# A change to a kernel

A Trainium2 kernel in Tile. Each change is traced through the code before it is run; then its result is given, and at the end why.

## The inputs

From the reference program:

~~~python
D_MODEL = 1024
BATCH = 1
SEQ = 1024
DEPTH = 2
N_META = 16
BLOCK = 128
META_PAD = BLOCK - N_META
RMS_EPS = 1e-6
NEG_INF = -1e30
LRU_WIDTH = D_MODEL // 2
LRU_HEADS = 8
LRU_BLOCK_W = LRU_WIDTH // LRU_HEADS
CONV_W = 4
LRU_C = 8.0
ATT_HEADS = 8
ATT_KV_HEADS = 2
ATT_HEAD_DIM = 64
WINDOW = 128
ROPE_THETA = 500000.0
ROT_DIM = ATT_HEAD_DIM // 4
Q_WIDTH = ATT_HEADS * ATT_HEAD_DIM
KV_WIDTH = ATT_KV_HEADS * ATT_HEAD_DIM
AB_IN_WIDTH = 2 * LRU_WIDTH + Q_WIDTH + 2 * KV_WIDTH
AB_OUT_WIDTH = LRU_WIDTH + Q_WIDTH
SPLIT_AB = (LRU_WIDTH, 2 * LRU_WIDTH, 2 * LRU_WIDTH + Q_WIDTH, 2 * LRU_WIDTH + Q_WIDTH + KV_WIDTH)
RET_HEADS = 4
RET_QK_DIM = D_MODEL // RET_HEADS
RET_V_DIM = 2 * D_MODEL // RET_HEADS
RET_THETA = 10000.0
RET_IN_WIDTH = 6 * D_MODEL
SPLIT_RET = (D_MODEL, 2 * D_MODEL, 4 * D_MODEL)
D_FF = -(-8 * D_MODEL // (3 * 256)) * 256
kernel_name = 'hybrid_rglru_swa_retention_block'
F32 = jnp.float32
~~~

The reference program's inputs, by name, type and shape:

~~~text
x: float32 [1, 1024, 1024]
meta_tokens: float32 [16, 1024]
mix_norm_ab: float32 [1, 1024]
ab_w_in: float32 [1, 1024, 1792]
lru_conv_w: float32 [1, 4, 512]
lru_conv_b: float32 [1, 512]
lru_w_a: float32 [1, 8, 64, 64]
lru_b_a: float32 [1, 8, 64]
lru_w_i: float32 [1, 8, 64, 64]
lru_b_i: float32 [1, 8, 64]
lru_lambda: float32 [1, 512]
q_norm: float32 [1, 64]
k_norm: float32 [1, 64]
attn_sinks: float32 [1, 8]
ab_w_out: float32 [1, 1024, 1024]
mix_norm_ret: float32 [1, 1024]
ret_w_in: float32 [1, 1024, 6144]
ret_w_out: float32 [1, 2048, 1024]
ffn_norm: float32 [2, 1024]
ffn_w_gu: float32 [2, 1024, 5632]
ffn_w_down: float32 [2, 2816, 1024]
~~~

## The kernel

This version passes the check below.

~~~python
from contextlib import ExitStack
import concourse.bass as bass
import concourse.tile as tile
from concourse import mybir
from concourse._compat import with_exitstack
F32 = mybir.dt.float32
F32R = mybir.dt.float32r
AF = mybir.ActivationFunctionType
ALU = mybir.AluOpType
AX = mybir.AxisListType
PSUM = bass.MemoryType.PSUM
P = 128
D = 1024
KD = 8
NM = 16
S = 1024
T = NM + S
HN = (528, 512)
H0 = (0, 528)
CH = ((0, 0, 264), (0, 264, 528), (1, 0, 512))
CHX = ((0, 16, 528), (1, 0, 512))
FT = 22
GROUPS = ((0, 1, 2, 3), (4, 5, 6, 7), (8, 9, 10, 11), (12, 13, 14, 15), (16, 17, 18, 19), (20, 21))
EPS = 1e-6
NH = 4
LOGG = tuple(1.0 - 2.0 ** (-5.0 - h) for h in range(NH))
W = 531
PK = {}
_o = 0
for _n, _w in (("g0", 8), ("g1", 8), ("g2", 8), ("g3", 8), ("cw", 16), ("cb", 4), ("ba", 4), ("bi", 4),
               ("lam", 4), ("sink", 8)):
    PK[_n] = _o
    _o += _w
NPK = _o
CK = {}
_o = 0
for _n, _w in (("ident", 128), ("ones", 128), ("kd", 4), ("kd0", 4), ("dq", 4), ("dq2", 4)):
    CK[_n] = _o
    _o += _w
NCK = _o
C0 = {}
_o = 0
for _n, _w in (("mask", 272), ("cos", 72), ("sin", 72), ("rep", 64), ("bm", 256)):
    C0[_n] = _o
    _o += _w
NC0 = _o
def block(b):
    if b == 0:
        return 0, 0, NM
    t = NM + P * (b - 1)
    return (0, t, P) if b <= 4 else (1, t - 528, P)
@with_exitstack
def tile_hybrid(ctx: ExitStack, tc, hT, wfm, wqkv, wo0, lruw, pk, qkg, ck, c0, ret_tab, ret_m,
                wgu0, wd0, wgu1, wd1, wr, wrv, wro, out):
    nc = tc.nc
    cp = ctx.enter_context(tc.tile_pool(name="cp", bufs=1))
    stg = ctx.enter_context(tc.tile_pool(name="stg", bufs=1))
    sl = ctx.enter_context(tc.tile_pool(name="sl", bufs=50))
    pp = ctx.enter_context(tc.tile_pool(name="pp", bufs=1, space=PSUM))
    uid = [0]
    def nm(s):
        uid[0] += 1
        return f"{s}{uid[0]}"
    def slot(s, dt=F32):
        return sl.tile([P, W], dt, tag="s", name=nm(s))
    def bank(tag="ax"):
        return pp.tile([P, 512], F32, tag=tag, bufs=5 if tag == "ps" else 3, name=nm(tag))
    pkt = cp.tile([P, NPK], F32, name="pkt")
    ckt = cp.tile([P, NCK], F32, name="ckt")
    mhalf = cp.tile([P, 16], F32, name="mhalf")
    nc.vector.memset(mhalf, -0.5)
    ident = ckt[:, CK["ident"]:CK["ident"] + P]
    ones = ckt[:, CK["ones"]:CK["ones"] + P]
    def par(n, i=0, w=1):
        return pkt[:, PK[n] + i:PK[n] + i + w]
    def cst(n, i=0, w=1):
        return ckt[:, CK[n] + i:CK[n] + i + w]
    def f32(ap):
        return ap.bitcast(F32)
    def unit(src, early=True, eng=nc.vector, pool=None):
        with tc.high_priority() if early else ExitStack():
            raw = stg.tile([P, 1024], F32, tag="raw", bufs=2, name=nm("raw"))
            nc.sync.dma_start(raw, src)
            hi = (pool or stg).tile([P, 1024], F32R, tag="hi", bufs=1 if pool else 3, name=nm("hi"))
            nc.scalar.copy(hi, raw)
            lo = (pool or stg).tile([P, 1024], F32R, tag="lo", bufs=1 if pool else 3, name=nm("lo"))
            eng.tensor_tensor(out=lo, in0=raw, in1=f32(hi), op=ALU.subtract)
        return hi, lo
    def mm3(ps, terms, first=True, last=True):
        n = len(terms)
        for i, ((ah, al), (bh, bl)) in enumerate(terms):
            nc.tensor.matmul(ps, ah, bh, start=first and i == 0, stop=False)
            nc.tensor.matmul(ps, ah, bl, start=False, stop=False)
            nc.tensor.matmul(ps, al, bh, start=False, stop=last and i == n - 1)
    def wterm(u, kk, m0, mw, stride):
        a = kk * stride + m0
        return u[0][:, a:a + mw], u[1][:, a:a + mw]
    def xterm(x, a, b):
        return x[0][:, a:b], x[1][:, a:b]
    def pow_mhalf(t, np_, n):
        nc.gpsimd.tensor_tensor(out=t, in0=t, in1=mhalf[:np_, :n], op=ALU.pow)
    rcols = {}
    def split(ht, kk, hf, gname):
        n = HN[hf]
        g = par(gname, kk)
        xh = slot("xh", F32R)
        nc.scalar.activation(xh[:, :n], ht[:, :n], AF.Copy, scale=g)
        xl = slot("xl", F32R)
        nc.vector.scalar_tensor_tensor(out=xl[:, :n], in0=ht[:, :n], scalar=g, in1=f32(xh[:, :n]),
                                       op0=ALU.mult, op1=ALU.subtract)
        return xh, xl
    def square(ht, kk, hf, acc, eng=nc.gpsimd):
        n = HN[hf]
        if kk == 0:
            nc.scalar.activation(acc[:, :n], ht[:, :n], AF.Square)
        else:
            sq = slot("sq")
            nc.scalar.activation(sq[:, :n], ht[:, :n], AF.Square)
            eng.tensor_tensor(out=acc[:, :n], in0=acc[:, :n], in1=sq[:, :n], op=ALU.add)
    def split_gain(ht, kk, hf, gname, acc):
        x = split(ht, kk, hf, gname)
        square(ht, kk, hf, acc)
        return x
    def stats(acc, hf, tag):
        blocks = range(0, 5) if hf == 0 else range(5, 9)
        rc = cp.tile([P, 9], F32, tag=f"rc{hf}", bufs=2, name=nm("rc"))
        big = [b for b in blocks if b > 0]
        ps = bank()
        for b in big:
            _, c, n = block(b)
            nc.tensor.matmul(ps[:, b:b + 1], acc[:, c:c + n], ones[:, 0:1], start=True, stop=True)
        nc.vector.tensor_scalar(rc[:, big[0]:big[-1] + 1], ps[:, big[0]:big[-1] + 1], 1.0 / D, EPS,
                                op0=ALU.mult, op1=ALU.add)
        pow_mhalf(rc[:, big[0]:big[-1] + 1], P, len(big))
        if hf == 0:
            ps = bank()
            nc.tensor.matmul(ps[:NM, 0:1], acc[:, 0:NM], ones[:, 0:1], start=True, stop=True)
            nc.vector.tensor_scalar(rc[:NM, 0:1], ps[:NM, 0:1], 1.0 / D, EPS, op0=ALU.mult, op1=ALU.add)
            pow_mhalf(rc[:NM, 0:1], NM, 1)
        R = sl.tile([P, W], F32, tag="R", bufs=3, name=nm("R"))
        ps = bank()
        for j, b in enumerate(big):
            dg = stg.tile([P, P], F32, tag="dg", bufs=2, name=nm("dg"))
            nc.vector.tensor_scalar(dg, ident, rc[:, b:b + 1], None, op0=ALU.mult)
            nc.tensor.matmul(ps[:, j * P:(j + 1) * P], ones, dg, start=True, stop=True)
        o = NM if hf == 0 else 0
        nc.scalar.copy(R[:, o:o + 512], ps)
        if hf == 0:
            dg = stg.tile([P, P], F32, tag="dg", bufs=2, name=nm("dg"))
            nc.vector.tensor_scalar(dg[:NM, :NM], ident[:NM, :NM], rc[:NM, 0:1], None, op0=ALU.mult)
            ps = bank()
            nc.tensor.matmul(ps[:, :NM], ones[:NM, :], dg[:NM, :NM], start=True, stop=True)
            nc.scalar.copy(R[:, 0:NM], ps[:, :NM])
        return rc, R
    def mul(out_, a, b, eng=None):
        (eng or nc.vector).tensor_tensor(out=out_, in0=a, in1=b, op=ALU.mult)
    def to_hilo(hi, lo, src):
        nc.scalar.copy(hi, src)
        nc.vector.tensor_tensor(out=lo, in0=src, in1=f32(hi), op=ALU.subtract)
    def load_h(kk, hf, eng):
        t = slot("h")
        eng.dma_start(t[:, :HN[hf]], hT[kk, :, H0[hf]:H0[hf] + HN[hf]])
        return t
    acc = [slot("acc0"), slot("acc1")]
    xn = [[None, None] for _ in range(KD)]
    R, rc = [None, None], [None, None]
    nc.sync.dma_start(pkt, pk)
    with tc.tile_pool(name="pre", bufs=1) as pre:
        def load_x(kk, hf):
            t = pre.tile([P, HN[hf]], F32, name=f"x{kk}_{hf}")
            nc.sync.dma_start(t, hT[kk, :, H0[hf]:H0[hf] + HN[hf]])
            return t
        xin = [[load_x(0, 0)], []]
        ux = [unit(wfm[0], False)]
        xin[0] += [load_x(kk, 0) for kk in range(1, KD)]
        nc.sync.dma_start(ckt, ck)
        ux.append(unit(wfm[1], False))
        xin[1] = [load_x(kk, 1) for kk in range(KD)]
        for hf in range(2):
            for kk in range(KD):
                xn[kk][hf] = split(xin[hf][kk], kk, hf, "g0")
            for kk in range(KD):
                square(xin[hf][kk], kk, hf, acc[hf], nc.vector)
            rc[hf], R[hf] = stats(acc[hf], hf, "m0")
    def proj(u, hf, c0, c1, stride=P, m0=0):
        ps = bank("ps")
        mm3(ps[:, :c1 - c0], [(wterm(u, kk, m0, P, stride), xterm(xn[kk][hf], c0, c1)) for kk in range(KD)])
        return ps[:, :c1 - c0]
    with tc.tile_pool(name="m0", bufs=1) as mp:
        c0t = mp.tile([P, NC0], F32, name="c0t")
        nc.scalar.dma_start(c0t, c0)
        qkgt = mp.tile([P, 128], F32, name="qkgt")
        nc.scalar.dma_start(qkgt, qkg)
        wa = slot("wa")
        wi = slot("wi")
        nc.gpsimd.dma_start(wa[:, :512], lruw[0])
        nc.gpsimd.dma_start(wi[:, :512], lruw[1])
        lctx, bctx = ExitStack(), ExitStack()
        cneg = mp.tile([P, 4], F32, name="cneg")
        cpos = mp.tile([P, 4], F32, name="cpos")
        la = lctx.enter_context(tc.tile_pool(name="la", bufs=1))
        def ltemp(s):
            return la.tile([P, 528], F32, tag="lt", bufs=9, name=nm(s))
        hl = [[None, None] for _ in range(4)]
        def rnn_in(*ms):
            us, xrs = {}, []
            for m in ms:
                us[m] = ux[m] if m < 2 else unit(wfm[m])
                xr = [slot("xr0"), slot("xr1")]
                nc.gpsimd.memset(xr[0][:, 0:3], 0.0)
                xrs.append(xr)
            for part in (CH[:2], CH[2:]) if len(ms) > 1 else (CH,):
                for m, xr in zip(ms, xrs):
                    for hf, a, b in part:
                        ps = proj(us[m], hf, a, b)
                        mul(xr[hf][:, 3 + a:3 + b], ps, R[hf][:, a:b])
            for xr in xrs:
                nc.gpsimd.tensor_copy(xr[1][:, 0:3], xr[0][:, 528:531])
            return xrs
        def recur(m, xr):
            xcs, rgs, igs, avs, mus = [], [], [], [], []
            for hf in range(2):
                n = HN[hf]
                x = xr[hf]
                xc = ltemp("xc")[:, :n]
                nc.vector.tensor_scalar(xc, x[:, 0:n], par("cw", m * 4), par("cb", m), op0=ALU.mult, op1=ALU.add)
                for j in range(1, 4):
                    nc.vector.scalar_tensor_tensor(out=xc, in0=x[:, j:j + n], scalar=par("cw", m * 4 + j), in1=xc,
                                                   op0=ALU.mult, op1=ALU.add)
                rg = ltemp("rg")[:, :n]
                hl[m][hf] = slot("hl")
                ig = hl[m][hf][:, :n]
                for dst, w_, b_ in ((rg, wa, "ba"), (ig, wi, "bi")):
                    for a, b in (((0, 264), (264, 528)) if hf == 0 else ((0, 512),)):
                        ps = bank()
                        nc.tensor.matmul(ps[:, :b - a], w_[:, m * P:(m + 1) * P], xc[:, a:b], start=True, stop=True)
                        nc.scalar.activation(dst[:, a:b], ps[:, :b - a], AF.Sigmoid, bias=par(b_, m))
                mul(ig, ig, xc, nc.gpsimd)
                rgs.append(rg)
                xcs.append(xc)
                igs.append(ig)
            for hf in range(2):
                n = HN[hf]
                av = ltemp("av")[:, :n]
                nc.scalar.activation(av, rgs[hf], AF.Exp, scale=cneg[:, m:m + 1])
                nc.scalar.activation(rgs[hf], rgs[hf], AF.Tanh, scale=cpos[:, m:m + 1])
                mu = xcs[hf]
                mul(mu, av, av, nc.gpsimd)
                nc.vector.scalar_tensor_tensor(out=mu, in0=mu, scalar=1.0, in1=rgs[hf], op0=ALU.add, op1=ALU.mult)
                avs.append(av)
                mus.append(mu)
            for hf in range(2):
                n = HN[hf]
                mu, ig = mus[hf], igs[hf]
                nc.scalar.activation(mu, mu, AF.Sqrt)
                if hf == 0:
                    nc.gpsimd.memset(mu[:, 0:1], 1.0)
                mul(ig, mu, ig, nc.gpsimd)
                init = 0.0 if hf == 0 else hl[m][0][:, 527:528]
                nc.vector.tensor_tensor_scan(ig, avs[hf], ig, init, op0=ALU.mult, op1=ALU.add)
        yr = [[None, None] for _ in range(4)]
        def gate_in(m):
            u = unit(wfm[4 + m])
            ts = [ltemp("gt"), ltemp("gt")]
            for hf, a, b in CH:
                ps = proj(u, hf, a, b)
                mul(ts[hf][:, a:b], ps, R[hf][:, a:b])
            for hf in range(2):
                n = HN[hf]
                nc.scalar.activation(ts[hf][:, :n], ts[hf][:, :n], AF.Gelu_apprx_tanh)
                mul(hl[m][hf][:, :n], ts[hf][:, :n], hl[m][hf][:, :n], nc.gpsimd)
        def gate_out(m):
            for hf in range(2):
                n = HN[hf]
                yr[m][hf] = (slot("yrh", F32R), slot("yrl", F32R))
                to_hilo(yr[m][hf][0][:, :n], yr[m][hf][1][:, :n], hl[m][hf][:, :n])
        xs = rnn_in(0, 1) + rnn_in(2) + rnn_in(3)
        lam = par("lam", 0, 4)
        ev = mp.tile([P, 4], F32, name="ev")
        t0 = mp.tile([P, 4], F32, name="t0")
        t1 = mp.tile([P, 4], F32, name="t1")
        t2 = mp.tile([P, 4], F32, name="t2")
        nc.vector.memset(ev, 2.718281828459045)
        nc.vector.tensor_scalar(t0, lam, -1.0, None, op0=ALU.mult)
        nc.vector.tensor_tensor(out=t1, in0=t0, in1=lam, op=ALU.min)
        nc.gpsimd.tensor_tensor(out=t1, in0=ev, in1=t1, op=ALU.pow)
        nc.vector.tensor_scalar(t2, t1, 2.0, None, op0=ALU.add)
        nc.vector.reciprocal(t2, t2)
        mul(t1, t1, t2)
        mul(t2, t1, t1)
        nc.vector.memset(cpos, 1.0 / 17)
        for j in (15, 13, 11, 9, 7, 5, 3, 1):
            mul(cpos, cpos, t2)
            nc.vector.tensor_scalar(cpos, cpos, 1.0 / j, None, op0=ALU.add)
        mul(cpos, cpos, t1)
        nc.vector.tensor_scalar(t0, t0, 0.0, None, op0=ALU.max)
        nc.vector.scalar_tensor_tensor(out=cpos, in0=cpos, scalar=2.0, in1=t0, op0=ALU.mult, op1=ALU.add)
        nc.vector.tensor_scalar(cneg, cpos, -8.0, None, op0=ALU.mult)
        nc.vector.tensor_scalar(cpos, cpos, 8.0, None, op0=ALU.mult)
        kTh = mp.tile([P, 8, 144], F32R, name="kTh")
        kTl = mp.tile([P, 8, 144], F32R, name="kTl")
        kTf = [t.rearrange("p b c -> p (b c)") for t in (kTh, kTl)]
        vt = mp.tile([P, 9, P], F32, name="vt")
        qT = [[slot("qT") for _ in range(2)] for _ in range(4)]
        def qk_norm(ps, b, n, nh):
            qs = mp.tile([P, 256], F32, tag="qs", bufs=6, name=nm("qs"))
            w_ = nh * 64
            r = rc[block(b)[0]][:n, b:b + 1]
            nc.scalar.activation(ps[:n, 256:256 + w_], ps[:n, :w_], AF.Square, scale=r)
            nc.scalar.activation(qs[:n, :w_], ps[:n, :w_], AF.Copy, scale=r)
            ss = mp.tile([P, 4], F32, tag="ss", bufs=4, name=nm("ss"))
            nc.vector.tensor_reduce(ss[:n, :nh], ps[:n, 256:256 + w_].rearrange("p (h d) -> p h d", d=64), axis=AX.X,
                                    op=ALU.add)
            nc.vector.tensor_scalar(ss[:n, :nh], ss[:n, :nh], 1.0 / 64, EPS, op0=ALU.mult, op1=ALU.add)
            pow_mhalf(ss[:n, :nh], n, nh)
            return qs, ss
        def qk_rope(b, n, nh, goff, qs, ss):
            q3 = qs[:n, :nh * 64].rearrange("p (h d) -> p h d", d=64)
            mul(q3, q3, ss[:n, :nh].unsqueeze(2).to_broadcast([n, nh, 64]))
            mul(q3, q3, qkgt[:n, goff:goff + 64].unsqueeze(1).to_broadcast([n, nh, 64]))
            c = c0t[:n, C0["cos"] + 8 * b:C0["cos"] + 8 * b + 8].unsqueeze(1).to_broadcast([n, nh, 8])
            s = c0t[:n, C0["sin"] + 8 * b:C0["sin"] + 8 * b + 8].unsqueeze(1).to_broadcast([n, nh, 8])
            rt = mp.tile([P, 4, 32], F32, tag="rt", bufs=2, name=nm("rt"))
            x1, x2 = q3[:, :, 0:8], q3[:, :, 8:16]
            mul(rt[:n, :nh, 0:8], x1, c)
            mul(rt[:n, :nh, 8:16], x2, s)
            mul(rt[:n, :nh, 16:24], x2, c)
            mul(rt[:n, :nh, 24:32], x1, s)
            nc.vector.tensor_tensor(out=x1, in0=rt[:n, :nh, 0:8], in1=rt[:n, :nh, 8:16], op=ALU.subtract)
            nc.vector.tensor_tensor(out=x2, in0=rt[:n, :nh, 16:24], in1=rt[:n, :nh, 24:32], op=ALU.add)
        def qk_transpose(grp, b, qs):
            hf, c, n = block(b)
            pt = bank()
            if grp == 2:
                nc.tensor.transpose(pt[:, :n], qs[:n, 0:P], ident[:n, :n])
                if b == 0:
                    to_hilo(kTh[:, :, 0:NM], kTl[:, :, 0:NM], pt[:, :NM].unsqueeze(1).to_broadcast([P, 8, NM]))
                else:
                    to_hilo(kTh[:, b - 1, NM:144], kTl[:, b - 1, NM:144], pt[:, :P])
            else:
                for j in range(2):
                    nc.tensor.transpose(pt[:, j * P:j * P + n], qs[:n, j * P:(j + 1) * P], ident[:n, :n])
                    nc.scalar.copy(qT[2 * grp + j][hf][:, c:c + n], pt[:, j * P:j * P + n])
        todo = []
        def qk_step(flush):
            if todo and (len(todo) > 1 or flush):
                k = -1 if flush else -2
                grp, b, n, qs, ss, done = todo[k]
                if not done:
                    qk_rope(b, n, 2 if grp == 2 else 4, 64 if grp == 2 else 0, qs, ss)
                    todo[k] = (grp, b, n, qs, ss, True)
            while todo and (len(todo) > 4 or flush):
                grp, b, n, qs, ss, _ = todo.pop(0)
                qk_transpose(grp, b, qs)
        recur(0, xs[0])
        for grp in (2, 0, 1):
            us = [unit(wqkv[grp, i], pool=mp if i else None) for i in range(2)]
            for b in range(9):
                hf, c, n = block(b)
                ps = bank("ps")
                mm3(ps[:n, :256], [(xterm(xn[kk][hf], c, c + n), wterm(us[kk // 4], kk % 4, 0, 256, 256))
                                   for kk in range(KD)])
                if grp == 2:
                    nc.scalar.activation(vt[:n, b, :], ps[:n, 128:256], AF.Copy, scale=rc[hf][:n, b:b + 1])
                todo.append((grp, b, n) + qk_norm(ps, b, n, 2 if grp == 2 else 4) + (False,))
                qk_step(False)
            m = (1, 2, 3)[(2, 0, 1).index(grp)]
            recur(m, xs[m])
        qk_step(True)
        for m in range(4):
            gate_in(m)
        for m in range(4):
            gate_out(m)
        lctx.close()
        bp = bctx.enter_context(tc.tile_pool(name="bp", bufs=1))
        nsk = mp.tile([P, 8], F32, name="nsk")
        nc.vector.tensor_scalar(nsk, par("sink", 0, 8), -1.0, None, op0=ALU.mult)
        vmb = []
        for g in range(2):
            ps = bank()
            nc.tensor.matmul(ps[:64, :64], c0t[:NM, C0["rep"]:C0["rep"] + 64], vt[:NM, 0, g * 64:(g + 1) * 64],
                             start=True, stop=True)
            v_ = mp.tile([64, 256], F32, name=f"vmb{g}")
            mul(v_.rearrange("p (h d) -> p h d", d=64), ps[:64, :64].unsqueeze(1).to_broadcast([64, 4, 64]),
                c0t[:64, C0["bm"]:C0["bm"] + 256].rearrange("p (h d) -> p h d", d=64))
            vmb.append(v_)
        ya = [[(slot("yah", F32R), slot("yal", F32R)) for _ in range(2)] for _ in range(4)]
        mask = c0t[:, C0["mask"]:C0["mask"] + 272]
        class Blk:
            pass
        def start_block(b):
            k = Blk()
            k.b = b
            k.hf, k.c, k.n = block(b)
            if b == 0:
                k.w0, k.w1, k.mk = 0, NM, mask[:NM, 144:160]
            elif b == 1:
                k.w0, k.w1, k.mk = 0, 144, mask[:, 128:272]
            else:
                k.w0 = (b - 2) * 144 + NM
                k.w1, k.mk = k.w0 + 272, mask
            k.segs = [0, 144] if b >= 2 else ([16] if b == 1 else [])
            k.mo = 128 if b >= 2 else 0
            k.den = bp.tile([P, 8], F32, tag="den", bufs=3, name=nm("den"))
            k.nmx = bp.tile([P, 8], F32, tag="nmx", bufs=3, name=nm("nmx"))
            k.p, k.sb, k.pm, k.pmT = {}, {}, {}, {}
            return k
        def queries(k):
            k.q = [bp.tile([P, 4, P], F32R, tag=t, bufs=2, name=nm(t)) for t in ("qh", "ql")]
            for i in range(4):
                s = qT[i][k.hf][:, k.c:k.c + k.n]
                nc.scalar.copy(k.q[0][:, i, :k.n], s)
                nc.gpsimd.tensor_tensor(out=k.q[1][:, i, :k.n], in0=s, in1=f32(k.q[0][:, i, :k.n]), op=ALU.subtract)
        def scores(k, g):
            n, wn = k.n, k.w1 - k.w0
            wm = 272 if k.b else wn
            gs = slice(g * 64, (g + 1) * 64)
            k.p[g] = bp.tile([P, 4, 272], F32, tag="p", bufs=3, name=nm("p"))
            for i in range(4):
                hd = g * 4 + i
                ps = bank("ps")
                mm3(ps[:n, :wm], [((k.q[0][gs, i, :n], k.q[1][gs, i, :n]), (kTf[0][gs, k.w0:k.w0 + wm],
                                                                           kTf[1][gs, k.w0:k.w0 + wm]))])
                sn = bp.tile([P, 272], F32, tag="sn", bufs=3, name=nm("sn"))
                nc.vector.tensor_tensor_reduce(sn[:n, :wn], ps[:n, :wn], k.mk, -0.125, nsk[:n, hd:hd + 1],
                                               ALU.add, ALU.min, k.nmx[:n, hd:hd + 1])
                nc.scalar.activation(k.p[g][:n, i, :wn], sn[:n, :wn], AF.Exp, bias=k.nmx[:n, hd:hd + 1], scale=-1.0,
                                     accum_out=k.den[:n, hd:hd + 1])
            k.pm[g] = bp.tile([P, 64], F32, tag="pm", bufs=2, name=nm("pm"))
            nc.gpsimd.tensor_copy(k.pm[g][:n].rearrange("p (h d) -> p h d", d=NM), k.p[g][:n, :, k.mo:k.mo + NM])
        def transposes(k, g):
            n = k.n
            k.sb[g] = []
            for off in k.segs:
                pt = bank()
                for i in range(4):
                    nc.tensor.transpose(pt[:, i * P:(i + 1) * P], k.p[g][:, i, off:off + P], ident)
                sb = slot("pT")[:, :512]
                (nc.scalar.copy if off else nc.vector.tensor_copy)(sb, pt)
                k.sb[g].append(sb)
            pt = bank()
            nc.tensor.transpose(pt[:64, :n], k.pm[g][:n], ident[:n, :n])
            k.pmT[g] = bp.tile([64, P], F32, tag="pmT", bufs=2, name=nm("pmT"))
            nc.vector.tensor_copy(k.pmT[g][:, :n], pt[:64, :n])
        def values(k, g):
            n, segs = k.n, k.sb[g]
            if g == 0:
                k.po = bank("ps")
            nc.tensor.matmul(k.po[:n, g * 256:(g + 1) * 256], k.pmT[g][:, :n], vmb[g], start=True, stop=not segs)
            for i in range(4):
                o = g * 256 + i * 64
                for j, sb in enumerate(segs):
                    nc.tensor.matmul(k.po[:n, o:o + 64], sb[:, i * P:(i + 1) * P],
                                     vt[:, k.b - len(segs) + 1 + j, g * 64:(g + 1) * 64],
                                     start=False, stop=i == 3 and j == len(segs) - 1)
            if g == 1:
                es = bp.tile([P, 8], F32, tag="es", bufs=2, name=nm("es"))
                nc.vector.tensor_tensor(out=es[:n], in0=k.nmx[:n], in1=nsk[:n], op=ALU.subtract)
                nc.scalar.activation(es[:n], es[:n], AF.Exp)
                nc.vector.tensor_tensor(out=k.den[:n], in0=k.den[:n], in1=es[:n], op=ALU.add)
                nc.vector.reciprocal(k.den[:n], k.den[:n])
                k.yt = slot("yt")[:, :512]
                mul(k.yt[:n].rearrange("p (h d) -> p h d", d=64), k.po[:n].rearrange("p (h d) -> p h d", d=64),
                    k.den[:n].unsqueeze(2).to_broadcast([n, 8, 64]))
        def finish(k):
            n, c = k.n, k.c
            pt = bank()
            for i in range(4):
                nc.tensor.transpose(pt[:, i * P:i * P + n], k.yt[:n, i * P:(i + 1) * P], ident[:n, :n])
            for i in range(4):
                to_hilo(ya[i][k.hf][0][:, c:c + n], ya[i][k.hf][1][:, c:c + n], pt[:, i * P:i * P + n])
        steps = []
        for b in range(9):
            k = start_block(b)
            steps += [(k, 0), (k, 1)]
        ns = len(steps)
        for i in range(ns + 4):
            if i == 0:
                queries(steps[0][0])
            if i % 2 == 1 and i + 1 < ns:
                queries(steps[i + 1][0])
            if i < ns:
                scores(*steps[i])
            if 0 <= i - 1 < ns:
                transposes(*steps[i - 1])
            if 0 <= i - 2 < ns:
                values(*steps[i - 2])
            if 0 <= i - 4 < ns and steps[i - 4][1] == 1:
                finish(steps[i - 4][0])
        bctx.close()
    y = yr + ya
    h = [[None, None] for _ in range(KD)]
    xn = [[None, None] for _ in range(KD)]
    acc = [slot("acc0"), slot("acc1")]
    for hf in range(2):
        for m in range(KD):
            u = unit(wo0[m])
            h[m][hf] = load_h(m, hf, nc.sync)
            for a, b in [(a, b) for f, a, b in CH if f == hf]:
                ps = bank("ps")[:, :b - a]
                mm3(ps, [(wterm(u, kk, 0, P, P), xterm(y[kk][hf], a, b)) for kk in range(KD)])
                nc.vector.tensor_tensor(out=h[m][hf][:, a:b], in0=ps, in1=h[m][hf][:, a:b], op=ALU.add)
            xn[m][hf] = split_gain(h[m][hf], m, hf, "g1", acc[hf])
        rc[hf], R[hf] = stats(acc[hf], hf, "f0")
    def ffn(wgu, wd, chunks, done):
        with tc.tile_pool(name=nm("ffn"), bufs=1) as fp:
            row = 0
            def hslot():
                return tuple(fp.tile([P, 528], F32R, tag="hid", bufs=17, name=nm("hid")) for _ in range(2))
            for grp in GROUPS:
                hid = {}
                for f in grp:
                    hid[f] = [hslot() for hf in range(2)]
                    ug = unit(wgu[f])
                    uu = unit(wgu[FT + f])
                    for hf, a, b in chunks:
                        n = b - a
                        ps = proj(ug, hf, a, b)
                        ta = fp.tile([P, 512], F32, tag="ta", bufs=3, name=nm("ta"))[:, :n]
                        mul(ta, ps, R[hf][:, a:b])
                        nc.scalar.activation(ta, ta, AF.Silu)
                        ps = proj(uu, hf, a, b)
                        tu = fp.tile([P, 512], F32, tag="tu", bufs=3, name=nm("tu"))[:, :n]
                        mul(tu, ps, R[hf][:, a:b])
                        mul(tu, tu, ta, nc.gpsimd)
                        to_hilo(hid[f][hf][0][:, a:b], hid[f][hf][1][:, a:b], tu)
                gw = len(grp)
                mw = 1024 // gw
                per = mw // P
                last = grp is GROUPS[-1]
                for hfs in ((0,), (1,)) if last else ((0, 1),):
                    for mu_ in range(gw):
                        u = unit(wd[row + mu_])
                        for j in range(per):
                            m = mu_ * per + j
                            for hf, a, b in chunks:
                                if hf not in hfs:
                                    continue
                                ps = bank("ps")[:, :b - a]
                                mm3(ps, [(wterm(u, i, j * P, P, mw), xterm(hid[f][hf], a, b))
                                         for i, f in enumerate(grp)])
                                nc.vector.tensor_tensor(out=h[m][hf][:, a:b], in0=ps, in1=h[m][hf][:, a:b],
                                                        op=ALU.add)
                            if last:
                                done(m, hfs[0])
                row += gw
    dr = ctx.enter_context(tc.tile_pool(name="dr", bufs=1, space=bass.MemoryType.DRAM))
    kept = {}
    def spill(m, hf):
        kept[m, hf] = dr.tile([P, HN[hf]], F32, name=f"keep{m}_{hf}")
        nc.sync.dma_start(kept[m, hf], h[m][hf][:, :HN[hf]])
    def unspill(m, hf):
        t = slot("h")
        nc.sync.dma_start(t[:, :HN[hf]], kept[m, hf])
        return t
    xn2 = [[None, None] for _ in range(KD)]
    acc2 = [None, None]
    def done0(m, hf):
        if hf:
            spill(m, 1)
            return
        if m == 0:
            acc2[0] = slot("acc0")
        xn2[m][0] = split_gain(h[m][0], m, 0, "g2", acc2[0])
    ffn(wgu0, wd0, CH, done0)
    xn = xn2
    rc[0], R[0] = stats(acc2[0], 0, "m1")
    xn3 = [[None, None] for _ in range(KD)]
    acc3 = [None, None]
    with tc.tile_pool(name="m1", bufs=1) as rp:
        rm = rp.tile([P, NH, P], F32, name="rm")
        nc.gpsimd.dma_start(rm, ret_m)
        st = [[rp.tile([P, 512], F32, name=f"S{hd}_{d}") for d in range(2)] for hd in range(NH)]
        for hf in range(2):
            n = HN[hf]
            q0 = NM if hf == 0 else 0
            cR, sR = slot("cR"), slot("sR")
            nc.gpsimd.dma_start(cR[:, :n], ret_tab[0, :, H0[hf]:H0[hf] + n])
            nc.gpsimd.dma_start(sR[:, :n], ret_tab[1, :, H0[hf]:H0[hf] + n])
            mul(cR[:, :n], cR[:, :n], R[hf][:, :n], nc.gpsimd)
            mul(sR[:, :n], sR[:, :n], R[hf][:, :n], nc.gpsimd)
            rng = [(a, b) for hh, a, b in CH if hh == hf]
            blocks = list(range(0, 5)) if hf == 0 else list(range(5, 9))
            def rotate(dst, base, hd, rngs):
                t = []
                lo, hi = rngs[0][0], rngs[-1][1]
                for d in range(2):
                    u = unit(wr[base + 2 * hd + d], eng=nc.gpsimd if d else nc.vector)
                    tc_, ts_ = slot("tc"), slot("ts")
                    for a, b in rngs:
                        ps = proj(u, hf, a, b)
                        mul(tc_[:, a:b], ps, cR[:, a:b])
                        mul(ts_[:, a:b], ps, sR[:, a:b])
                    t.append((tc_[:, lo:hi], ts_[:, lo:hi]))
                    if d == 0:
                        yield
                (c1, s1), (c2, s2) = t
                nc.gpsimd.tensor_tensor(out=dst[0][:, lo:hi], in0=c1, in1=s2, op=ALU.subtract)
                nc.gpsimd.tensor_tensor(out=dst[1][:, lo:hi], in0=c2, in1=s1, op=ALU.add)
                yield
            def keys(hd):
                dst = [slot("kf0"), slot("kf1")]
                return dst, rotate(dst, 8, hd, rng)
            kf, kgen = keys(0)
            for _ in kgen:
                pass
            for hd in range(NH):
                qf = [slot("qf0"), slot("qf1")]
                for _ in rotate(qf, 0, hd, [(q0, q0 + 512)]):
                    pass
                V = {b: (slot("Vh", F32R), slot("Vl", F32R)) for b in blocks}
                for cg in range(2):
                    cs = slice(cg * 256, (cg + 1) * 256)
                    pv = {}
                    for i in range(2):
                        u = unit(wrv[hd, cg, i], eng=nc.gpsimd if i else nc.vector)
                        for b in blocks:
                            _, c, bn = block(b)
                            if i == 0:
                                pv[b] = bank("ps")
                            mm3(pv[b][:bn, :256], [(xterm(xn[4 * i + kk][hf], c, c + bn), wterm(u, kk, 0, 256, 256))
                                                   for kk in range(4)], i == 0, i == 1)
                            if i == 1:
                                r = rc[hf][:bn, b:b + 1]
                                vh, vl = V[b][0][:bn, cs], V[b][1][:bn, cs]
                                nc.scalar.activation(vh, pv[b][:bn, :256], AF.Copy, scale=r)
                                nc.vector.scalar_tensor_tensor(out=vl, in0=pv[b][:bn, :256], scalar=r, in1=f32(vh),
                                                               op0=ALU.mult, op1=ALU.subtract)
                sg = rp.tile([P, 4, 512], F32, tag="sg", bufs=1, name=nm("sg"))
                am, kd, on, sp = {}, {}, {}, {}
                yh = rp.tile([P, 4, 512], F32R, tag="yh", bufs=1, name=nm("yh"))
                yl = rp.tile([P, 4, 512], F32R, tag="yl", bufs=1, name=nm("yl"))
                def gate(e):
                    u = unit(wr[16 + 4 * hd + e], eng=nc.gpsimd if e % 2 else nc.vector)
                    ps = proj(u, hf, q0, q0 + 512)
                    mul(sg[:, e, :], ps, R[hf][:, q0:q0 + 512])
                    nc.scalar.activation(sg[:, e, :], sg[:, e, :], AF.Silu)
                def split_state(d):
                    sh = rp.tile([P, 512], F32R, tag=f"sh{d}", bufs=1, name=nm("sh"))
                    so = rp.tile([P, 512], F32R, tag=f"so{d}", bufs=1, name=nm("so"))
                    to_hilo(sh, so, st[hd][d])
                    sp[d] = (sh, so)
                def first(b):
                    _, c, bn = block(b)
                    if b > 0:
                        ps = bank()
                        for d in range(2):
                            nc.tensor.matmul(ps[:, :P], kf[d][:, c:c + P], qf[d][:, c:c + P],
                                             start=d == 0, stop=d == 1)
                        a_ = rp.tile([P, P], F32, tag="am", bufs=1, name=nm("am"))
                        mul(a_, ps[:, :P], rm[:, hd, :])
                        qs, ams = [], None
                        for j, s in enumerate((qf[0][:, c:c + P], qf[1][:, c:c + P], a_)):
                            xh = rp.tile([P, P], F32R, tag=f"fh{j}", bufs=2, name=nm("fh"))
                            xl = rp.tile([P, P], F32R, tag=f"fl{j}", bufs=2, name=nm("fl"))
                            nc.scalar.copy(xh, s)
                            nc.gpsimd.tensor_tensor(out=xl, in0=s, in1=f32(xh), op=ALU.subtract)
                            qs.append((xh, xl))
                        am[b] = qs
                    if b < 8:
                        ps = bank()
                        for d in range(2):
                            nc.tensor.transpose(ps[:bn, d * P:(d + 1) * P], kf[d][:, c:c + bn], ident)
                        s = cst("kd" if b else "kd0", hd)[:bn]
                        xh = rp.tile([P, 256], F32R, tag="kh", bufs=2, name=nm("kh"))
                        xl = rp.tile([P, 256], F32R, tag="kl", bufs=2, name=nm("kl"))
                        nc.scalar.activation(xh[:bn], ps[:bn, :256], AF.Copy, scale=s)
                        nc.vector.scalar_tensor_tensor(out=xl[:bn], in0=ps[:bn, :256], scalar=s, in1=f32(xh[:bn]),
                                                       op0=ALU.mult, op1=ALU.subtract)
                        kd[b] = (xh, xl)
                def second(b):
                    _, c, bn = block(b)
                    v = (V[b][0][:bn, :512], V[b][1][:bn, :512])
                    if b > 0:
                        pu = bank()
                        mm3(pu, [(am[b][2], v), (am[b][0], sp[0]), (am[b][1], sp[1])])
                        ss = rp.tile([P, 1], F32, tag="ss", bufs=2, name=nm("ss"))
                        on[b] = slot("on")[:, :512]
                        nc.scalar.activation(on[b], pu, AF.Square, accum_out=ss)
                        nc.vector.tensor_scalar(ss, ss, cst("dq2", hd), EPS, op0=ALU.mult, op1=ALU.add)
                        pow_mhalf(ss, P, 1)
                        mul(ss, ss, cst("dq", hd))
                        nc.scalar.activation(on[b], pu, AF.Copy, scale=ss)
                    if b < 8:
                        for d in range(2):
                            ps = bank()
                            mm3(ps, [((kd[b][0][:bn, d * P:(d + 1) * P], kd[b][1][:bn, d * P:(d + 1) * P]), v)])
                            if b == 0:
                                nc.scalar.copy(st[hd][d], ps)
                            else:
                                nc.vector.scalar_tensor_tensor(out=st[hd][d], in0=st[hd][d],
                                                               scalar=float(LOGG[hd] ** P), in1=ps,
                                                               op0=ALU.mult, op1=ALU.add)
                            if b != blocks[-1]:
                                split_state(d)
                def third(b):
                    _, c, _n = block(b)
                    ps = bank()
                    for e in range(4):
                        nc.tensor.transpose(ps[:, e * P:(e + 1) * P], on[b][:, e * P:(e + 1) * P], ident)
                    yc = slice(c - q0, c - q0 + P)
                    yt = slot("yt")[:, :512].rearrange("p (e t) -> p e t", t=P)
                    mul(yt, ps.rearrange("p (e t) -> p e t", t=P), sg[:, :, yc])
                    nc.scalar.copy(yh[:, :, yc], yt)
                    nc.gpsimd.tensor_tensor(out=yl[:, :, yc], in0=yt, in1=f32(yh[:, :, yc]), op=ALU.subtract)
                fill = [(lambda e=e: gate(e)) for e in range(4)]
                if hd < NH - 1:
                    kf2, kgen = keys(hd + 1)
                    fill += [lambda: next(kgen), lambda: next(kgen)]
                skip = 2 if hf == 0 and hd == NH - 1 else (1 if hd == NH - 1 else 0)
                if hf == 1:
                    for d in range(2):
                        split_state(d)
                first(blocks[0])
                for i, b in enumerate(blocks):
                    if not (hd == NH - 1 and (i == len(blocks) - 1 or i + 1 < skip)):
                        fill.pop(0)()
                    second(b)
                    if i + 1 < len(blocks):
                        first(blocks[i + 1])
                if len(fill) > 1 or hd == NH - 1:
                    fill.pop(0)()
                for b in blocks[-4:]:
                    third(b)
                for f in fill:
                    f()
                if hd < NH - 1:
                    kf = kf2
                elif hf == 0:
                    acc2[1] = slot("acc1")
                    for kk in range(KD):
                        h[kk][1] = unspill(kk, 1)
                        xn[kk][1] = split_gain(h[kk][1], kk, 1, "g2", acc2[1])
                else:
                    acc3[0] = slot("acc0")
                    for kk in range(KD):
                        h[kk][0] = unspill(kk, 0)
                        xn3[kk][0] = split_gain(h[kk][0], kk, 0, "g3", acc3[0])
                    acc3[1] = slot("acc1")
                for u_ in range(4):
                    u = unit(wro[hd, u_], eng=nc.gpsimd if u_ % 2 else nc.vector)
                    for j in range(2):
                        m = 2 * u_ + j
                        ps = bank("ps")
                        mm3(ps, [(wterm(u, e, j * P, P, 256), (yh[:, e, :], yl[:, e, :])) for e in range(4)])
                        nc.vector.tensor_tensor(out=h[m][hf][:, q0:q0 + 512], in0=ps, in1=h[m][hf][:, q0:q0 + 512],
                                                op=ALU.add)
                        if hd == NH - 1 and hf == 0:
                            spill(m, 0)
                        if hd == NH - 1 and hf == 1:
                            xn3[m][1] = split_gain(h[m][1], m, 1, "g3", acc3[1])
            if hf == 0:
                rc[1], R[1] = stats(acc2[1], 1, "m1")
    xn = xn3
    for hf in range(2):
        rc[hf], R[hf] = stats(acc3[hf], hf, "f1")
    def done1(m, hf):
        o = NM if hf == 0 else 0
        nc.sync.dma_start(out[m, :, hf * 512:(hf + 1) * 512], h[m][hf][:, o:o + 512])
    ffn(wgu1, wd1, CHX, done1)
def _constants():
    import numpy as np
    f = np.float32
    ck = np.zeros((P, NCK), f)
    ck[:, CK["ident"]:CK["ident"] + P] = np.eye(P)
    ck[:, CK["ones"]:CK["ones"] + P] = 1.0
    idx = np.arange(P, dtype=np.float64)
    rm = np.zeros((P, NH, P), f)
    for h, g in enumerate(LOGG):
        ck[:, CK["kd"] + h] = g ** (P - 1.0 - idx) / 16.0
        ck[:NM, CK["kd0"] + h] = g ** (NM - 1.0 - idx[:NM]) / 16.0
        ck[:, CK["dq"] + h] = g ** (idx + 1.0)
        ck[:, CK["dq2"] + h] = g ** (2.0 * (idx + 1.0)) / 512.0
        rm[:, h, :] = np.where(idx[:, None] <= idx[None, :], (g ** -(idx + 1.0) / 16.0)[:, None], 0.0)
    def table(rot, theta):
        half = rot // 2
        inv = np.power(f(theta), -np.arange(half, dtype=f) / f(half)).astype(f)
        ang = (np.arange(T, dtype=f)[:, None] * inv[None, :]).astype(f)
        return np.cos(ang.astype(np.float64)).astype(f), np.sin(ang.astype(np.float64)).astype(f)
    ac, as_ = table(16, 500000.0)
    c0 = np.zeros((P, NC0), f)
    i = np.arange(P)[:, None]
    j = np.arange(P)[None, :]
    neg = f(-8e30)
    c0[:, 0:128] = np.where(j > i, f(0), neg)
    c0[:, 144:272] = np.where(j <= i, f(0), neg)
    for b in range(9):
        n = NM if b == 0 else P
        t0 = 0 if b == 0 else NM + P * (b - 1)
        c0[:n, C0["cos"] + 8 * b:C0["cos"] + 8 * b + 8] = ac[t0:t0 + n]
        c0[:n, C0["sin"] + 8 * b:C0["sin"] + 8 * b + 8] = as_[t0:t0 + n]
    for h in range(4):
        for k in range(NM):
            c0[k, C0["rep"] + h * NM + k] = 1.0
        c0[h * NM:(h + 1) * NM, C0["bm"] + h * 64:C0["bm"] + (h + 1) * 64] = 1.0
    rc, rs = table(256, 10000.0)
    return ck, c0, np.ascontiguousarray(np.stack([rc.T, rs.T])), rm
def _layout(inp):
    import numpy as np
    a = {k: np.asarray(v) for k, v in inp.items()}
    ac = np.ascontiguousarray
    def fm(w):
        k, m = w.shape
        return ac(w.reshape(k // P, P, m // P, P).transpose(2, 1, 0, 3).reshape(m // P, P, -1))
    def tm(w):
        k, m = w.shape
        return ac(w.reshape(2, 4, P, m // 256, 256).transpose(3, 0, 2, 1, 4).reshape(m // 256, 2, P, 1024))
    def down(w):
        rows = []
        for g in GROUPS:
            n = len(g)
            mw = 1024 // n
            blk = w[g[0] * P:(g[-1] + 1) * P].reshape(n, P, n, mw).transpose(2, 1, 0, 3)
            rows.append(blk.reshape(n, P, 1024))
        return ac(np.concatenate(rows))
    def cols(v):
        return v.reshape(-1, P).T
    hT = ac(np.concatenate([a["meta_tokens"], a["x"][0]]).T.reshape(KD, P, T))
    win = a["ab_w_in"][0]
    perm = np.concatenate([np.arange(64) + 64 * h for h in (0, 4, 1, 5, 2, 6, 3, 7)])
    wqkv = tm(np.concatenate([win[:, 1024:1536][:, perm], win[:, 1536:1792]], axis=1))
    lruw = np.zeros((2, P, 4, P), win.dtype)
    for i, n in enumerate(("lru_w_a", "lru_w_i")):
        w = a[n][0]
        for h in range(8):
            o = (h % 2) * 64
            lruw[i, o:o + 64, h // 2, o:o + 64] = w[h]
    pk = np.concatenate([cols(a["mix_norm_ab"][0]), cols(a["ffn_norm"][0]), cols(a["mix_norm_ret"][0]),
                         cols(a["ffn_norm"][1]),
                         a["lru_conv_w"][0].reshape(4, 4, P).transpose(2, 1, 0).reshape(P, 16),
                         cols(a["lru_conv_b"][0]), cols(a["lru_b_a"][0].reshape(-1)),
                         cols(a["lru_b_i"][0].reshape(-1)), cols(a["lru_lambda"][0]),
                         np.broadcast_to(a["attn_sinks"][0], (P, 8))], axis=1)
    qkg = np.concatenate([np.broadcast_to(a["q_norm"][0], (P, 64)), np.broadcast_to(a["k_norm"][0], (P, 64))], axis=1)
    ck, c0, rt, rm = _constants()
    wr = a["ret_w_in"][0]
    wv = wr[:, 2048:4096]
    wro = a["ret_w_out"][0].reshape(NH, 4, P, 4, 256).transpose(0, 3, 2, 1, 4).reshape(NH, 4, P, 1024)
    return {
        "hT": hT, "wfm": fm(win[:, :1024]), "wqkv": wqkv, "wo0": fm(a["ab_w_out"][0]),
        "lruw": lruw.reshape(2, P, 512), "pk": ac(pk), "qkg": ac(qkg), "ck": ck, "c0": c0,
        "ret_tab": rt, "ret_m": rm,
        "wgu0": fm(a["ffn_w_gu"][0]), "wd0": down(a["ffn_w_down"][0]),
        "wgu1": fm(a["ffn_w_gu"][1]), "wd1": down(a["ffn_w_down"][1]),
        "wr": fm(np.concatenate([wr[:, :2048], wr[:, 4096:]], axis=1)),
        "wrv": tm(wv).reshape(NH, 2, 2, P, 1024), "wro": ac(wro),
    }
_INS = ["hT", "wfm", "wqkv", "wo0", "lruw", "pk", "qkg", "ck", "c0", "ret_tab", "ret_m",
        "wgu0", "wd0", "wgu1", "wd1", "wr", "wrv", "wro"]
def kernel(**inputs):
    import numpy as _np
    import concourse.bacc as _bacc
    from concourse.bass_utils import run_bass_kernel_spmd as _run
    nc = _bacc.Bacc("TRN2", target_bir_lowering=False, num_devices=1)
    lay = _layout(inputs)
    arrays, args = {}, []
    for name in _INS:
        a = _np.ascontiguousarray(lay[name])
        arrays[f"in_{name}_dram"] = a
        args.append(nc.dram_tensor(f"in_{name}_dram", a.shape, mybir.dt.from_np(a.dtype), kind="ExternalInput").ap())
    args.append(nc.dram_tensor("out_0_dram", (KD, P, S), F32, kind="ExternalOutput").ap())
    with tile.TileContext(nc) as tc:
        tile_hybrid(tc, *args)
    r = _run(nc, [arrays], core_ids=[0])
    o = r.results[0]["out_0_dram"]
    return _np.ascontiguousarray(_np.asarray(o).reshape(D, S).T)[None]
~~~

## The check

Each version is built for the chip and then run in the instruction-level simulator with its race detector on. The run must end, and the outputs must be finite and agree with the reference within bounds. A version can fail by a data race, a semaphore race, a deadlock, NaN or inf, wrong values, a read of memory that it has not written, or a refusal by the build. The simulator fills memory that was never written with NaN and refuses most reads of bytes that still belong to an earlier tile. Tile gives a tile its slot at its first write; tiles of one tag take their slots in the order in which the code first writes them, while other ready work may be reordered; a deadlock over slots is found when the kernel is built.

## Change 1, to the kernel above

~~~diff
--- before.py
+++ after.py
@@ -64,7 +64,7 @@
     def slot(s, dt=F32):
         return sl.tile([P, W], dt, tag="s", name=nm(s))
     def bank(tag="ax"):
-        return pp.tile([P, 512], F32, tag=tag, bufs=5 if tag == "ps" else 3, name=nm(tag))
+        return pp.tile([P, 512], F32, tag=tag, bufs=4, name=nm(tag))
     pkt = cp.tile([P, NPK], F32, name="pkt")
     ckt = cp.tile([P, NCK], F32, name="ckt")
     mhalf = cp.tile([P, 16], F32, name="mhalf")
@@ -109,14 +109,19 @@
         nc.vector.scalar_tensor_tensor(out=xl[:, :n], in0=ht[:, :n], scalar=g, in1=f32(xh[:, :n]),
                                        op0=ALU.mult, op1=ALU.subtract)
         return xh, xl
-    def square(ht, kk, hf, acc, eng=nc.gpsimd):
+    def square(ht, kk, hf, acc):
         n = HN[hf]
         if kk == 0:
             nc.scalar.activation(acc[:, :n], ht[:, :n], AF.Square)
-        else:
-            sq = slot("sq")
-            nc.scalar.activation(sq[:, :n], ht[:, :n], AF.Square)
-            eng.tensor_tensor(out=acc[:, :n], in0=acc[:, :n], in1=sq[:, :n], op=ALU.add)
+            return
+        o = NM if hf == 0 else 0
+        ps = bank()
+        nc.scalar.activation(ps, ht[:, o:n], AF.Square)
+        nc.vector.tensor_tensor(out=acc[:, o:n], in0=ps, in1=acc[:, o:n], op=ALU.add)
+        if o:
+            sq = stg.tile([P, NM], F32, tag="sq", bufs=2, name=nm("sq"))
+            nc.scalar.activation(sq, ht[:, :o], AF.Square)
+            nc.gpsimd.tensor_tensor(out=acc[:, :o], in0=acc[:, :o], in1=sq, op=ALU.add)
     def split_gain(ht, kk, hf, gname, acc):
         x = split(ht, kk, hf, gname)
         square(ht, kk, hf, acc)
@@ -180,7 +185,7 @@
             for kk in range(KD):
                 xn[kk][hf] = split(xin[hf][kk], kk, hf, "g0")
             for kk in range(KD):
-                square(xin[hf][kk], kk, hf, acc[hf], nc.vector)
+                square(xin[hf][kk], kk, hf, acc[hf])
             rc[hf], R[hf] = stats(acc[hf], hf, "m0")
     def proj(u, hf, c0, c1, stride=P, m0=0):
         ps = bank("ps")
@@ -493,15 +498,21 @@
     xn = [[None, None] for _ in range(KD)]
     acc = [slot("acc0"), slot("acc1")]
     for hf in range(2):
+        if hf == 1:
+            for m in range(KD):
+                xn[m][0] = split_gain(h[m][0], m, 0, "g1", acc[0])
+            rc[0], R[0] = stats(acc[0], 0, "f0")
+        for m in range(KD):
+            h[m][hf] = load_h(m, hf, nc.sync)
         for m in range(KD):
             u = unit(wo0[m])
-            h[m][hf] = load_h(m, hf, nc.sync)
             for a, b in [(a, b) for f, a, b in CH if f == hf]:
                 ps = bank("ps")[:, :b - a]
                 mm3(ps, [(wterm(u, kk, 0, P, P), xterm(y[kk][hf], a, b)) for kk in range(KD)])
                 nc.vector.tensor_tensor(out=h[m][hf][:, a:b], in0=ps, in1=h[m][hf][:, a:b], op=ALU.add)
-            xn[m][hf] = split_gain(h[m][hf], m, hf, "g1", acc[hf])
-        rc[hf], R[hf] = stats(acc[hf], hf, "f0")
+    for m in range(KD):
+        xn[m][1] = split_gain(h[m][1], m, 1, "g1", acc[1])
+    rc[1], R[1] = stats(acc[1], 1, "f0")
     def ffn(wgu, wd, chunks, done):
         with tc.tile_pool(name=nm("ffn"), bufs=1) as fp:
             row = 0
@@ -617,7 +628,7 @@
                         for b in blocks:
                             _, c, bn = block(b)
                             if i == 0:
-                                pv[b] = bank("ps")
+                                pv[b] = bank("ps" if b else "ax")
                             mm3(pv[b][:bn, :256], [(xterm(xn[4 * i + kk][hf], c, c + bn), wterm(u, kk, 0, 256, 256))
                                                    for kk in range(4)], i == 0, i == 1)
                             if i == 1:
@@ -702,7 +713,8 @@
                     yt = slot("yt")[:, :512].rearrange("p (e t) -> p e t", t=P)
                     mul(yt, ps.rearrange("p (e t) -> p e t", t=P), sg[:, :, yc])
                     nc.scalar.copy(yh[:, :, yc], yt)
-                    nc.gpsimd.tensor_tensor(out=yl[:, :, yc], in0=yt, in1=f32(yh[:, :, yc]), op=ALU.subtract)
+                    eng = nc.vector if b % 2 else nc.gpsimd
+                    eng.tensor_tensor(out=yl[:, :, yc], in0=yt, in1=f32(yh[:, :, yc]), op=ALU.subtract)
                 fill = [(lambda e=e: gate(e)) for e in range(4)]
                 if hd < NH - 1:
                     kf2, kgen = keys(hd + 1)
~~~

### Trace

1. The diff, hunk by hunk.
 - `bank`: both PSUM tags now have `bufs=4`; `ps` goes from 5 to 4 and `ax` from 3 to 4.
 - `square`: the `eng` argument goes, and the `sq` slot of tag `s` goes. A 512-wide square goes to an `ax` bank and VectorE adds it. The 16 meta columns go to a new `stg` tag `sq`, [128,16], 2 buffers.
 - The first-layer call of `square` drops `nc.vector`.
 - The `wo0` section loads all eight `h[m][hf]` before the projections. `split_gain` and `stats` of half 0 move to the start of half 1, and those of half 1 move after the loop.
 - Retention values: `pv[0]` takes an `ax` bank.
 - `third`: the `yl` subtraction goes to VectorE for odd `b`.

2. PSUM space: 4 + 4 = 8 banks of 2 KiB, and `[P, 512]` F32 is exactly one bank. The Trainium skill's PSUM page gives 8 banks per partition. It fits, with no bank shared between live tiles.

3. Which code holds several `ps` banks at once? The value loop does: `pv` is filled for every block at i=0 and evacuated only at i=1. For hf=0 the blocks are 0..4, five tiles. With `bank("ps" if b else "ax")`, b=0 takes `ax` and b=1..4 take four `ps`. For hf=1 the blocks are 5..8, four `ps`. No sixth request comes before the evacuation: at i=1 the second `unit` uses only SBUF. At cg=1 the next `pv[0]`, if it takes the old one's bank, waits for two readers of the old one, the `activation` and the `scalar_tensor_tensor`, and both depend only on i=1 matmuls already written. No cycle.

4. Does `pv[0]` in `ax` disturb other groups? It writes `[:16, :256]` with start at i=0 and accumulates at i=1 in its own bank, so no other `first_mm` clears its bits. While it lives, three `ax` banks remain; `first`, `second` and `third` need at most two at once (`pu` beside a state `ps`), and come later in code.

5. Other holders of `ps`, now 4. In attention, `k.po = bank("ps")` lives from `values(k,0)` to `values(k,1)`. In between `scores` takes four banks one after another, each released by `tensor_tensor_reduce`. One `po` leaves three, and the reduce needs only `k.mk`, `nsk`, `nmx` and `sn`; none of these waits for `po`. `qk_norm` uses one bank per block, `proj` one per chunk. Closed.

6. `square` by hand. hf=0: n=528, o=16, so `ht[:, 16:528]` is 512 wide, the width of `ps`, and `acc[:, 16:528]` matches. The meta part is `ht[:, :16]` into `sq` [128,16]. hf=1: o=0, `ht[:, 0:512]`, and `if o` skips the rest. kk=0 writes all of `acc[:, :n]` first, so every later read of `acc` finds bytes. Columns 0..15 and 16..527 together cover what `stats` reads.

7. Legality. The ScalarE write to PSUM is fp32, 4 bytes, which the PSUM page allows. VectorE reads one PSUM operand (`ps`) and one from SBUF (`acc`), within the limit of one PSUM input. GpSimd touches only `acc` and `sq`, both SBUF. The ScalarE write and the VectorE read of one bank are a producer and a consumer of one tile, which Tile orders by semaphore; two live tiles never share a bank. The values are the same fp32 sums.

8. Is any caller still passing `eng` to `square`? `split_gain` calls `square(ht, kk, hf, acc)` and the first-layer call is edited. None is left.

9. Can `ax` and `s` form a cycle through `square`? A bank is held until the add, which needs `acc`; `acc` takes its slot after `xh` and `xl` of kk=0. At the half-0 split the later `xh` and `xl` slots wait for `y[.][0]` to be freed, by matmuls into `ps`. Those need `wo0` units, `y` and the adds into preloaded `h`, never a later `ax` bank. `finish`, which does use `ax` to fill `ya`, stands earlier in code, so its banks come first. No cycle.

10. Slots of tag `s` (50) in the `wo0` section. `y` is 8 x 2 halves x 2 = 32. The half-0 loads make 40. The half-0 projections need no further slot, so all finish and free 16: 16 + 8 = 24. Then `xn[.][0]` 16 and `acc[0]` 1 make 41, and the half-1 loads 8 make 49. The half-1 projections then free 16, giving 33. `xn[.][1]` 16 and `acc[1]` make 50 even if `acc[0]` has not yet gone. It fits; the old interleaved form could momentarily fill all 50 and lean on `ps` banks, whereas this one does not.

11. The half-1 loads stand in code ahead of the half-1 `raw` loads, both on the sync queue. Could a blocked load stop the unit that must free its slot? Their slots come from the half-0 projections, whose units precede them in code; a high-priority unit issued earlier only helps. Closed.

12. Moved reads. `xn[m][0]` reads `h[m][0][:, :528]` after the adds over 0:264 and 264:528; `xn[m][1]` reads 0:512 after its add. `R[0]`, `rc[0]`, `R[1]` and `rc[1]` are all set before `ffn`. The old `R` tiles have no readers left in `wo0`, and the `R` tag has 3 buffers.

13. Later `split_gain` uses. In `done0`, h takes 16 and the old `xn` frees after the last group's projections; `xn2` 16 and `acc2[0]` fit. At the last retention head, `h`, `xn` and `acc` slots are requested in the old order without `sq`, so slot pressure only falls. There kk=0's square writes `acc2[1]` before `unspill(1, 1)` asks for a slot, so no bank can wait on an unallotted `acc2[1]`.

14. SBUF space in bytes, tiles rounded to 32 per partition: tag `s` and `R`, 53 x 2144 = 113632; `stg` 33792; `cp` 1696; total 149120. The retention pool is 62016: `rm` 2048, states 16384, `sg`/`yh`/`yl` 24576, `sh`/`so` 8192, `am` 512, `fh`/`fl` 6144, `kh`/`kl` 4096, `ss` 64. Sum 211136; the new `sq` adds 128, giving 211264. The attention phase is 149120 + 35040 + 26304 + 128 = 210592. The SBUF page gives about 208 KiB usable, 212992. It fits by about 1,600 bytes.

15. `third`: for odd `b` VectorE computes `yl` from `yt` and `yh`, both SBUF from partition 0, so the different-quadrant hang does not arise. `eng` is local to `third`. The ScalarE copy writing `yh` is ordered by Tile ahead of it.

16. Weighing: no step left a fault. The riskiest new point is five simultaneous `pv` groups with four `ps` banks, closed by `bank("ps" if b else "ax")`. Next is slot pressure in `wo0`, which peaks at 50 of 50 and closes because half-0 `y` is freed before the `xn` slots are needed. The thinnest remaining margin is SBUF space. The forecast is a pass.

Verdict before the run: it passes the check (chance of passing: 90 in 100).

### Result

The version passed the check.

## Why change 1 passed

A near version deadlocked:

~~~text
DeadlockException: Deadlock detected!
Tile sq839_4554 (needed by I-4555, InstActivation from kernel.py::118) is waiting for a slot of tag 's' of pool 'sl' (bufs=50); all of that tag's slots are held by acc1734_3869, h738_3876, h746_3941, h755_4008, h764_4075, h773_4142, h782_4209, h791_4276, h800_4343, h820_4442, h827_4481, h835_4522, xh741_3930, xh749_3995, xh758_4062, xh767_4129, xh776_4196, xh785_4263, xh794_4330, xh803_4397, xh822_4470, xh829_4509, xh837_4550, xl742_3932, xl750_3997, xl759_4064, xl768_4131, xl777_4198, xl786_4265, xl795_4332, xl804_4399, xl823_4472, xl830_4511, xl838_4552, yah371_2577, yah375_2581, yah379_2585 [cut]
[cut]
~~~

From that version to this one (the hunks that bear on the fault; one other is left out):

~~~diff
--- before.py
+++ after.py
@@ -110,12 +110,17 @@
                                        op0=ALU.mult, op1=ALU.subtract)
         return xh, xl
-    def square(ht, kk, hf, acc, eng=nc.gpsimd):
+    def square(ht, kk, hf, acc):
         n = HN[hf]
         if kk == 0:
             nc.scalar.activation(acc[:, :n], ht[:, :n], AF.Square)
-        else:
-            sq = slot("sq")
-            nc.scalar.activation(sq[:, :n], ht[:, :n], AF.Square)
-            eng.tensor_tensor(out=acc[:, :n], in0=acc[:, :n], in1=sq[:, :n], op=ALU.add)
+            return
+        o = NM if hf == 0 else 0
+        ps = bank()
+        nc.scalar.activation(ps, ht[:, o:n], AF.Square)
+        nc.vector.tensor_tensor(out=acc[:, o:n], in0=ps, in1=acc[:, o:n], op=ALU.add)
+        if o:
+            sq = stg.tile([P, NM], F32, tag="sq", bufs=2, name=nm("sq"))
+            nc.scalar.activation(sq, ht[:, :o], AF.Square)
+            nc.gpsimd.tensor_tensor(out=acc[:, :o], in0=acc[:, :o], in1=sq, op=ALU.add)
     def split_gain(ht, kk, hf, gname, acc):
         x = split(ht, kk, hf, gname)
@@ -494,13 +499,19 @@
     acc = [slot("acc0"), slot("acc1")]
     for hf in range(2):
+        if hf == 1:
+            for m in range(KD):
+                xn[m][0] = split_gain(h[m][0], m, 0, "g1", acc[0])
+            rc[0], R[0] = stats(acc[0], 0, "f0")
+        for m in range(KD):
+            h[m][hf] = load_h(m, hf, nc.sync)
         for m in range(KD):
             u = unit(wo0[m])
-            h[m][hf] = load_h(m, hf, nc.sync)
             for a, b in [(a, b) for f, a, b in CH if f == hf]:
                 ps = bank("ps")[:, :b - a]
                 mm3(ps, [(wterm(u, kk, 0, P, P), xterm(y[kk][hf], a, b)) for kk in range(KD)])
                 nc.vector.tensor_tensor(out=h[m][hf][:, a:b], in0=ps, in1=h[m][hf][:, a:b], op=ALU.add)
-            xn[m][hf] = split_gain(h[m][hf], m, hf, "g1", acc[hf])
-        rc[hf], R[hf] = stats(acc[hf], hf, "f0")
+    for m in range(KD):
+        xn[m][1] = split_gain(h[m][1], m, 1, "g1", acc[1])
+    rc[1], R[1] = stats(acc[1], 1, "f0")
     def ffn(wgu, wd, chunks, done):
         with tc.tile_pool(name=nm("ffn"), bufs=1) as fp:
~~~

The place most likely to break is tag `s` (50 slots) in the `wo0` section. The near version's message prints 34 holders besides the `yah` names: one `acc`, eleven `h`, eleven `xh` and eleven `xl`. That is all of half 0 plus three `m` of half 1. The remaining 16 fit the half-1 `y`; the list is cut, so that is likely. Tile `sq839_4554` therefore waits at half 1, `m` = 2.

The half-1 `y` is free only after the projections of `m` = 3 to 7. Each fills one `ps` bank, and its add needs `h[m][1]`, whose slot is asked for after `sq`. Four banks let 3 to 6 run and leave `m` = 7 without one. The original's five banks would have held all five.

Here the loop `h[m][hf] = load_h(m, hf, nc.sync)` claims all eight half-1 tiles before the projections: 8 + 16 + 1 + 8 + 16 = 49. Every add then has its operand, banks drain and `y` goes. The half-1 `split_gain` loop follows, at most 33 + 17 = 50, since `ps = bank()` took `sq` out of tag `s`. Deciding rule, as the check section states it: tiles of one tag are first written, and so get their slots, in the order in which the code writes them. Removing `sq` without the reorder would likely still stick, at `h[3][1]` (not run).

The trace in hindsight. The forecast was right, and step 10 decided it: its 49 and 50 recount correctly, and it saw that the old interleaving leaned on `ps` banks. It did not count those banks: five needed, four given. Step 16 is false where it says the 50 "closes because half-0 `y` is freed before the `xn` slots are needed": the 50 is reached in the half-1 split, after the half-1 `y` has been freed, as step 10 itself has it. Step 16 also ranked the `pv` groups first, while the near run failed in `wo0`. Step 3 is false where it says that the two readers of the old `pv[0]` "depend only on i=1 matmuls already written": at cg=0 they also make the first writes to `V[b]`, so they need slots of tag `s`, and they read `rc[hf]`; the pass shows that this did no harm. The byte sums of step 14 recount to 211264 and 210592. The pass settles the open doubts over slots, banks and space in the build; it does not settle chip behaviour.

To carry over. When a PSUM tag loses a buffer, count how many finished matmul groups must park there while their evacuation waits for a slot that stands later in another tag's order. Claiming the evacuation's operands before the matmul loop removes that dependence here.
